# A change to a kernel

A Trainium2 kernel in Tile. Each change is traced through the code before it is run; then its result is given, and at the end why.

## The inputs

From the reference program:

~~~python
D_MODEL = 1024
BATCH = 1
SEQ = 256
DEPTH = 2
MIX_WIDTH = D_MODEL
POOL_WIDTH = D_MODEL // 2
POOL_WINDOWS = (2, 4, 8, 16)
POOL_GROUPS = len(POOL_WINDOWS)
POOL_GC = POOL_WIDTH // POOL_GROUPS
HEAD_DIM = 64
NSA_HEADS = (MIX_WIDTH - POOL_WIDTH) // HEAD_DIM
KV_GROUPS = 2
HEADS_PER_GROUP = NSA_HEADS // KV_GROUPS
N_BRANCH = 3
CMP_LEN = 32
CMP_STRIDE = 16
SEL_LEN = 64
SEL_TOPN = 16
WINDOW = 512
Q_BLOCK = 128
D_FF = 4 * D_MODEL
ROPE_THETA = 10000.0
EPS = 1e-6
NEG = -1e30
FORCED_SCORE = 1e4
Q_COLS = NSA_HEADS * HEAD_DIM
KV_COLS = KV_GROUPS * HEAD_DIM
GATE_COLS = NSA_HEADS * N_BRANCH
IN_COLS = POOL_WIDTH + Q_COLS + 2 * N_BRANCH * KV_COLS + GATE_COLS
kernel_name = "hybrid_pool_nsa_adaln_trunk"
_drawn_inputs = setup_inputs
def setup_inputs(seed: int = 0) -> dict:
    key = jax.random.key(seed)
    ks = jax.random.split(key, 20)
    f32 = jnp.float32
    L, D = DEPTH, D_MODEL
    nrm = lambda k, shape, s: jax.random.normal(k, shape, f32) * s
    return {
        "x": nrm(ks[0], (BATCH, SEQ, D), 1.0),
        "c": nrm(ks[1], (BATCH, D), 1.0),
        "w_mod": nrm(ks[2], (L, D, 6 * D), 0.5 * D ** -0.5),
        "b_mod": nrm(ks[3], (L, 6 * D), 0.01),
        "norm1": 1.0 + nrm(ks[4], (L, D), 0.05),
        "norm2": 1.0 + nrm(ks[5], (L, D), 0.05),
        "w_in": nrm(ks[6], (L, D, IN_COLS), D ** -0.5),
        "pool_w": nrm(ks[7], (L, POOL_GROUPS, POOL_GC, POOL_GC), POOL_GC ** -0.5),
        "pool_scale": 0.5 + nrm(ks[8], (L, POOL_WIDTH), 0.1),
        "q_norm": 1.0 + nrm(ks[9], (L, HEAD_DIM), 0.05),
        "k_norm": 1.0 + nrm(ks[10], (L, N_BRANCH, HEAD_DIM), 0.05),
        "cmp_pe": nrm(ks[11], (L, 2, CMP_LEN, HEAD_DIM), 0.5),
        "cmp_w1": nrm(ks[12], (L, 2, CMP_LEN * HEAD_DIM, HEAD_DIM), (CMP_LEN * HEAD_DIM) ** -0.5),
        "cmp_w2": nrm(ks[13], (L, 2, HEAD_DIM, HEAD_DIM), HEAD_DIM ** -0.5),
        "w_out": nrm(ks[14], (L, MIX_WIDTH, D), MIX_WIDTH ** -0.5),
        "w_ff1": nrm(ks[15], (L, D, D_FF), D ** -0.5),
        "w_ff2": nrm(ks[16], (L, D_FF, D), D_FF ** -0.5),
    }
def setup_inputs(seed=0):
    import zlib
    import numpy as np
    out = dict(_drawn_inputs(seed))
    spreads = {}
    factors = {'norm1': 6.2, 'q_norm': 8.0, 'k_norm': 8.0}
    for name, (base, spread) in spreads.items():
        noise = np.random.default_rng([zlib.crc32(name.encode()), seed]).standard_normal(out[name].shape)
        drawn = base * np.exp(spread * noise) if base else spread * noise
        out[name] = __import__('jax').numpy.asarray(drawn.astype(out[name].dtype))
    for name, factor in factors.items():
        out[name] = (out[name] * factor).astype(out[name].dtype)
    return out
~~~

## The kernel

This version passes the check below. Lines that stand in the diff are not repeated here, as marked.

~~~python
import math
from contextlib import ExitStack
import numpy as np
import concourse.bass as bass
import concourse.tile as tile
from concourse import mybir
from concourse._compat import with_exitstack
F32 = mybir.dt.float32
F32R = mybir.dt.float32r
BF16 = mybir.dt.bfloat16
AF = mybir.ActivationFunctionType
ALU = mybir.AluOpType
AX = mybir.AxisListType
L, D, S, P = 2, 1024, 256, 128
NT = S // P
KD = D // P
DFF = 4096
KF = DFF // P
# ... lines 19 to 29 stand in the diff
    return ap.bitcast(F32)
@with_exitstack
def trunk(ctx: ExitStack, tc: tile.TileContext, ins, out):
    nc = tc.nc
    V, A, G, T, SP = nc.vector, nc.scalar, nc.gpsimd, nc.tensor, nc.sync
    const = ctx.enter_context(tc.tile_pool(name="const", bufs=1))
    state = ctx.enter_context(tc.tile_pool(name="state", bufs=1))
    wraw = ctx.enter_context(tc.tile_pool(name="wraw", bufs=6))
    wsp = ctx.enter_context(tc.tile_pool(name="wsp", bufs=5))
    small = ctx.enter_context(tc.tile_pool(name="small", bufs=2))
    ps = ctx.enter_context(tc.tile_pool(name="ps", bufs=2, space=bass.MemoryType.PSUM))
    def bank(tag, bufs, name):
        return ps.tile([P, 512], F32, tag=tag, bufs=bufs, name=name)
    def acc_bank(name):
        return bank("acc", 2, name)
    def s_bank(name):
        return bank("s", 4, name)
    def t_bank(name):
        return bank("t", 2, name)
    ident = const.tile([P, P], F32, name="ident")
    SP.dma_start(ident, ins["ident"])
    ccol = const.tile([P, KD], F32, name="ccol")
    SP.dma_start(ccol, ins["c"])
    vec = const.tile([P, L, NV], F32, name="vec")
    SP.dma_start(vec, ins["vec"])
    xT = state.tile([P, KD, S], F32, name="xT")
    SP.dma_start(xT, ins["x"])
    ones = const.tile([P, 2], F32, name="ones")
    V.memset(ones, 1.0)
    mhalf = const.tile([P, 12], F32, name="mhalf")
    V.memset(mhalf, -0.5)
    ce = const.tile([P, KD], F32, name="ce")
    A.activation(ce, ccol, AF.Exp, scale=-1.0)
    V.tensor_scalar(ce, ce, 1.0, None, op0=ALU.add)
    V.reciprocal(ce, ce)
    V.tensor_mul(ce, ce, ccol)
    cb = const.tile([P, D], F32, name="cb")
    for h in range(2):
        pc = t_bank("pc")
        for k in range(4):
            T.matmul(pc[:, k * P:(k + 1) * P], ce[:, 4 * h + k:4 * h + k + 1].to_broadcast([P, P]), ident,
                     start=True, stop=True)
        A.copy(cb[:, h * 512:(h + 1) * 512], pc)
    mod = const.tile([P, L, 48], F32, name="mod")
    def mod_block(l, b):
        w = wraw.tile([P, NA], F32, tag="raw", name="wm")
        SP.dma_start(w[:, :D], ins["w_mod"][l, b])
        V.scalar_tensor_tensor(w[:, :D], w[:, :D], 1.0, cb, op0=ALU.mult, op1=ALU.mult,
                               accum_out=mod[:, l, b:b + 1])
# ... lines 79 to 86 stand in the diff
        hi = wsp.tile([P, NA], F32R, tag="hi", name="hi")
        lo = wsp.tile([P, NA], F32R, tag="lo", name="lo")
        A.copy(hi[:, :n], w[:, :n])
        V.tensor_tensor(lo[:, :n], w[:, :n], raw(hi[:, :n]), op=ALU.subtract)
        return hi[:, :n], lo[:, :n]
    def mm3(o, lhs, rhs, start, stop, **kw):
        T.matmul(o, lhs[0], rhs[0], start=start, stop=False, **kw)
        T.matmul(o, lhs[0], rhs[1], start=False, stop=False, **kw)
        T.matmul(o, lhs[1], rhs[0], start=False, stop=stop, **kw)
    def sumsq_chunk(acc, k):
        sq = small.tile([P, S], F32, tag="sq", name="sq")
        A.activation(sq, xT[:, k], AF.Square)
        if k == 0:
            G.tensor_copy(acc, sq)
        elif k < KD - 1:
            G.tensor_add(acc, acc, sq)
        return sq
    def rnorm(acc, sq):
        pss = t_bank("pss")
        for t in range(NT):
            ts = slice(t * P, (t + 1) * P)
            T.matmul(pss[:, 2 * t:2 * t + 2], acc[:, ts], ones, start=True, stop=False)
            T.matmul(pss[:, 2 * t:2 * t + 2], sq[:, ts], ones, start=False, stop=True)
        v = small.tile([P, 2], F32, tag="v", name="v")
        V.tensor_scalar(v, pss[:, 0:4:2], 1.0 / D, EPS, op0=ALU.mult, op1=ALU.add)
        r = small.tile([P, 2], F32, tag="r", name="r")
        G.tensor_tensor(r, v, mhalf[:, :2], op=ALU.pow)
        pr = t_bank("pr")
        for t in range(NT):
            T.matmul(pr[:, t * P:(t + 1) * P], r[:, t:t + 1].to_broadcast([P, P]), ident, start=True, stop=True)
# ... lines 117 to 134 stand in the diff
        sq = sumsq_chunk(acc0, k)
    rb = rnorm(acc0, sq)
    late = {}
    def late_consts():
# ... lines 139 to 145 stand in the diff
        late["identb"] = const.tile([P, P], BF16, name="identb")
# ... lines 147 to 176 stand in the diff
            ca = rp.tile([P, NT, 3, HD], F32, name="ca")
            sb = rp.tile([P, NT, 3, HD], F32, name="sb")
            for t in range(NT):
                for tab, src, go in ((ca, cosT, 0), (sb, sinT, 3)):
                    G.tensor_mul(tab[:, t], src[:, t], gain[:, l, go:go + 3])
            def by_type(a):
                return ((a[:, :8].unsqueeze(1), 0, 1, 8), (a[:, 8:].rearrange("p (y h) d -> p y h d", y=2), 1, 2, 2))
            def mul_tab(o, a, tab, c):
# ... lines 185 to 211 stand in the diff
                            sb[:, t], slice(32 * h, 32 * h + 32))
# ... lines 213 to 239 stand in the diff
            SP.dma_start(w2, ins["cmp_w2"][l])
# ... lines 241 to 250 stand in the diff
            for m in range(16):
                T.matmul(ph[:, :62], w1[:, m], tb[:, m], start=(m == 0), stop=(m == 15))
            cx = ap.tile([P, 30], F32, name="cx")
            for kv in range(2):
                hs = slice(kv * HD, (kv + 1) * HD)
                V.tensor_copy(cx[hs], ph[hs, 30 * kv:30 * kv + 30])
                V.tensor_scalar(cx[hs], cx[hs], ph[hs, 60 + kv:61 + kv], None, op0=ALU.add)
            cy = ap.tile([P, 30], F32, name="cy")
            A.activation(cy, cx, AF.Exp, scale=-1.0)
            V.tensor_scalar(cy, cy, 1.0, None, op0=ALU.add)
            V.reciprocal(cy, cy)
            V.tensor_mul(cy, cy, cx)
            pkv = t_bank("pkv")
            T.matmul(pkv[:30, :P], cy, w2, start=True, stop=True)
            kv_s = ap.tile([30, 2, HD], F32, name="kvs")
            V.tensor_copy(kv_s, pkv[:30, :P].rearrange("p (a d) -> p a d", a=2))
            kq = ap.tile([30, HD], F32, name="kq")
            kss = ap.tile([30, 1], F32, name="kss")
            A.activation(kq, kv_s[:, 0], AF.Square, accum_out=kss)
            V.tensor_scalar(kss, kss, 1.0 / HD, EPS, op0=ALU.mult, op1=ALU.add)
            krs = ap.tile([30, 1], F32, name="krs")
            G.tensor_tensor(krs, kss, mhalf[:30, :1], op=ALU.pow)
            ck = ap.tile([30, 2, HD], F32, name="ck")
            V.tensor_mul(ck, late["cmpc"], late["cmpg"][:, l])
            kn = ap.tile([30, HD], F32, name="kn")
            V.tensor_scalar(kn, kv_s[:, 0], krs, None, op0=ALU.mult)
            kr = ap.tile([30, HD], F32, name="kr")
            for h in range(2):
                V.tensor_mul(kr[:, 32 * h:32 * h + 32], kn[:, 32 - 32 * h:64 - 32 * h], ck[:, 1, 32 * h:32 * h + 32])
            V.tensor_mul(kn, kn, ck[:, 0])
            V.tensor_add(kn, kn, kr)
            kbd = ap.tile([30, 2, HD], F32, name="kbd")
            for g in range(2):
                V.tensor_scalar(kbd[:, g], kn, late["half"][:, g:g + 1], None, op0=ALU.mult)
            pkc = t_bank("pkc")
            T.transpose(pkc[:, :30], kbd.rearrange("p g d -> p (g d)"), ident[:30, :30])
            kcT = ap.tile([P, 30], F32, name="kcT")
            V.tensor_copy(kcT, pkc[:, :30])
            pv = t_bank("pv")
            T.matmul(pv[:120, :HD], late["rep"], kv_s[:, 1], start=True, stop=True)
            vrep = ap.tile([120, HD], F32, name="vrep")
            V.tensor_copy(vrep, pv[:120, :HD])
            bv = ap.tile([120, 8, HD], F32, name="bv")
            V.tensor_mul(bv, vrep.unsqueeze(1).to_broadcast([120, 8, HD]),
                         late["bmask"].unsqueeze(2).to_broadcast([120, 8, HD]))
            oc = []
            for t in range(NT):
                pc = t_bank("psc")
                for j in range(4):
                    T.matmul(pc[:, 30 * j:30 * j + 30], qT[:, j, t * P:(t + 1) * P], kcT, start=True, stop=True)
                sc = ab.tile([P, 8, NCMP], F32, tag="sc", name="sc")
                V.tensor_add(sc, pc[:, :120].rearrange("p (h n) -> p h n", n=NCMP),
                             late["cmask"][:, t, 0].unsqueeze(1).to_broadcast([P, 8, NCMP]))
                mx = ab.tile([P, 8], F32, tag="mx", name="mx")
                V.tensor_reduce(mx, sc, axis=AX.X, op=ALU.max)
                V.tensor_sub(sc, sc, mx.unsqueeze(2).to_broadcast([P, 8, NCMP]))
                A.activation(sc, sc, AF.Exp)
                sm = ab.tile([P, 8], F32, tag="sm", name="sm")
                V.tensor_reduce(sm, sc, axis=AX.X, op=ALU.add)
                V.reciprocal(sm, sm)
                V.tensor_mul(sm, sm, gate[:, t, 0:8])
                V.tensor_mul(sc, sc, sm.unsqueeze(2).to_broadcast([P, 8, NCMP]))
                V.tensor_mul(sc, sc, late["cmask"][:, t, 1].unsqueeze(1).to_broadcast([P, 8, NCMP]))
                pt = t_bank("pct")
                T.transpose(pt[:120, :P], sc.rearrange("p h n -> p (h n)"), ident)
                pT = ab.tile([120, P], F32, tag="pcT", name="pcT")
                V.tensor_copy(pT, pt[:120, :P])
                po = t_bank("poc")
                T.matmul(po, pT, bv.rearrange("p h d -> p (h d)"), start=True, stop=True)
                o = ap.tile([P, 512], F32, name=f"oc{t}")
                A.copy(o, po)
                oc.append(o)
            def attend(t):
                po = [s_bank(f"po{b}") for b in range(2)]
                nk = t + 1
                sums = ap.tile([P, 2, 8], F32, name=f"sums{t}")
                for j in range(4):
                    for g in range(2):
                        hd = 2 * j + g
                        gs = slice(g * HD, (g + 1) * HD)
                        sc = s_bank("sc")
                        n = nk * P
                        s3 = sc[:, :2 * n].rearrange("p (b k) -> p b k", b=2)
                        for kb in range(nk):
                            ks = slice(kb * P, (kb + 1) * P)
                            T.matmul(s3[:, :, ks], qT[gs, j, t * P:(t + 1) * P], kT[gs, :, ks],
                                     start=True, stop=kb < t)
                        T.matmul(s3[:, :, t * P:], late["identb"],
                                 late["diagb"].unsqueeze(1).to_broadcast([P, 2, P]), start=False, stop=True)
                        nm = ab.tile([P, 2], F32, tag="nm", bufs=3, name="nm")
                        V.tensor_reduce(nm, s3, axis=AX.X, op=ALU.max, negate=True)
                        p = ab.tile([P, 2, S], F32, tag="p", bufs=3, name="p")
                        for b in range(2):
                            A.activation(p[:, b, :n], s3[:, b], AF.Exp, bias=nm[:, b:b + 1],
                                         accum_out=sums[:, b, hd:hd + 1])
                        pt = t_bank("pt")
                        for b in range(2):
                            for kb in range(nk):
                                i = b * nk + kb
                                T.transpose(pt[:, i * P:(i + 1) * P], p[:, b, kb * P:(kb + 1) * P], ident)
                        pT = ab.tile([P, 4, P], F32, tag="pT", bufs=3, name="pT")
# ... lines 352 to 360 stand in the diff
                for b in range(2):
                    tmp = ab.tile([P, 8, HD], F32, tag="ot", name="ot")
                    V.tensor_mul(tmp, po[b].rearrange("p (h d) -> p h d", d=HD),
                                 co[:, b].unsqueeze(2).to_broadcast([P, 8, HD]))
                    V.tensor_add(oc[t], oc[t], tmp.rearrange("p h d -> p (h d)"))
                pt = t_bank("pot")
                for j in range(4):
# ... lines 368 to 404 stand in the diff
                    for n2 in range(2):
                        n = 2 * nb + n2
# ... lines 407 to 444 stand in the diff
                    hi, lo = load_split(ins["w_ff2"][l, n, b], D)
                    for k in range(8):
                        ws = slice(k * P, (k + 1) * P)
# ... lines 448 to 466 stand in the diff
    inv = f(10000.0) ** (-np.arange(half, dtype=f) * f(2.0) / f(HD))
    def rot(pos):
        ang = pos.astype(f)[:, None] * inv[None, :]
        c, s = np.cos(ang), np.sin(ang)
        return np.concatenate([c, c], 1).astype(f), np.concatenate([-s, s], 1).astype(f)
    c, s = rot(np.arange(S))
    scale = f(1.0 / math.sqrt(HD))
    by_tok = lambda a: np.ascontiguousarray(a.reshape(NT, P, *a.shape[1:]).swapaxes(0, 1))
    cos = by_tok(np.stack([c * scale, c, c], 1))
    sin = by_tok(np.stack([s * scale, s, s], 1))
    end = np.arange(NCMP) * 16 + 31
    cc, cs = rot(end)
    cmpc = np.tile(np.stack([cc, cs], 1), (2, 1, 1))
    vis = end[None, :] <= np.arange(S)[:, None]
    cmask = by_tok(np.stack([np.where(vis, 0, NEG), vis], 1).astype(f))
    diag = np.where(np.arange(P)[None, :] <= np.arange(P)[:, None], 0, NEG).astype(f)
    hf = np.zeros((30, 2), f)
    hf[:15, 0] = 1
    hf[15:, 1] = 1
# ... lines 486 to 492 stand in the diff
    i = {k: np.asarray(v) for k, v in i.items()}
    o = {}
    o["x"] = i["x"][0].T.reshape(KD, P, S).swapaxes(0, 1)
    o["c"] = i["c"][0].reshape(KD, P).T
    order = [1, 0, 2, 4, 3, 5]
    wm = i["w_mod"].reshape(L, D, 6, KD, P)[:, :, order]
    o["w_mod"] = wm.transpose(0, 2, 3, 4, 1).reshape(L, 48, P, D)
    bm = i["b_mod"].reshape(L, 6, KD, P)[:, order].reshape(L, 48, P)
    o["vec"] = np.concatenate([bm, i["norm1"].reshape(L, KD, P), i["norm2"].reshape(L, KD, P),
                               i["pool_scale"].reshape(L, 4, P)], 1).transpose(2, 0, 1)
    w = i["w_in"]
    u, q, kv, gt = w[..., :512], w[..., 512:1024], w[..., 1024:1792], w[..., 1792:]
    q = q.reshape(L, D, 2, 4, HD).swapaxes(2, 3).reshape(L, D, 512)
    kv = kv.reshape(L, D, 2, 3, P)
    gt = gt.reshape(L, D, 2, 4, 3).transpose(0, 1, 4, 3, 2).reshape(L, D, 24)
    o["w_a"] = np.concatenate([q, kv[:, :, 0, 1], kv[:, :, 0, 2], kv[:, :, 1, 1], kv[:, :, 1, 2], gt],
                              -1).reshape(L, KD, P, NA)
    wb = np.concatenate([u, kv[:, :, 0, 0], kv[:, :, 1, 0]], -1)
    o["w_b"] = wb.reshape(L, KD, P, 6, P).transpose(0, 3, 2, 1, 4).reshape(L, 6, P, D)
    o["pool_w"] = i["pool_w"].transpose(0, 2, 1, 3)
    sw = lambda a: np.concatenate([a[..., 32:], a[..., :32]], -1)
    g = np.concatenate([i["q_norm"][:, None], i["k_norm"][:, 1:]], 1)
    g = np.concatenate([g, sw(g)], 1)
    o["gain"] = np.broadcast_to(g[None], (P, L, 6, HD))
    kc = i["k_norm"][:, 0]
    o["cmpg"] = np.broadcast_to(np.stack([kc, sw(kc)], 1)[None], (30, L, 2, HD))
    w1 = i["cmp_w1"].reshape(L, 2, 16, P, HD)
    o["cmp_w1"] = w1.transpose(0, 3, 2, 1, 4).reshape(L, P, 16, P)
    w2 = np.zeros((L, 2, HD, 2, HD), i["cmp_w2"].dtype)
    for a in range(2):
        w2[:, a, :, a] = i["cmp_w2"][:, a]
    o["cmp_w2"] = w2.reshape(L, P, P)
    o["cmp_pe"] = i["cmp_pe"].reshape(L, 2, 16, P).transpose(0, 3, 2, 1)
    wo = i["w_out"]
    nsa = wo[:, 512:].reshape(L, 2, 4, HD, D).swapaxes(1, 2).reshape(L, 512, D)
    wo = np.concatenate([wo[:, :512], nsa], 1).reshape(L, 2, 4, P, 4, 2, P)
    o["w_out"] = wo.transpose(0, 1, 4, 3, 2, 5, 6).reshape(L, 2, 4, P, D)
    o["w_ff1"] = i["w_ff1"].reshape(L, KD, P, KF, P).transpose(0, 3, 2, 1, 4).reshape(L, KF, P, D)
    o["w_ff2"] = i["w_ff2"].reshape(L, 4, 8, P, KD, P).transpose(0, 4, 1, 3, 2, 5).reshape(L, KD, 4, P, D)
    return o
def kernel(**inputs):
    import concourse.bacc as _bacc
    from concourse.bass_utils import run_bass_kernel_spmd as _run
    nc = _bacc.Bacc("TRN2", target_bir_lowering=False, num_devices=1)
    arrays, args = {}, {}
    for name, a in {**_layout(inputs), **_tables()}.items():
        a = np.ascontiguousarray(a)
        arrays[f"in_{name}"] = a
        args[name] = nc.dram_tensor(f"in_{name}", a.shape, mybir.dt.from_np(a.dtype), kind="ExternalInput").ap()
    out = nc.dram_tensor("out_0", (P, KD, S), F32, kind="ExternalOutput").ap()
    with tile.TileContext(nc) as tc:
        trunk(tc, args, out)
    r = _run(nc, [arrays], core_ids=[0])
    got = r.results[0]["out_0"]
    return np.ascontiguousarray(np.asarray(got).transpose(2, 1, 0).reshape(1, S, D))
~~~

## The check

Each version is built for the chip and then run in the instruction-level simulator with its race detector on. The run must end, and the outputs must be finite and agree with the reference within bounds. A version can fail by a data race, a semaphore race, a deadlock, NaN or inf, wrong values, a read of memory that it has not written, or a refusal by the build. The simulator fills memory that was never written with NaN and refuses most reads of bytes that still belong to an earlier tile. Tile gives a tile its slot at its first write; tiles of one tag take their slots in the order in which the code first writes them, while other ready work may be reordered; a deadlock over slots is found when the kernel is built.

## Change 1, to the kernel above

~~~diff
--- before.py
+++ after.py
@@ -19,11 +19,12 @@
 HD = 64
 NCMP = 15
 NA = 1048
-AG = (350, 350, 348)
+AG = (512, 256, 280)
 EPS = 1e-6
 NEG = -1e30
 WINDOWS = (2, 4, 8, 16)
 PAD = 16
+EARLY_FF = 4
 NV = 48 + 8 + 8 + 4
 O_SC1, O_SH1, O_G1, O_SC2, O_SH2, O_G2 = 0, 8, 16, 24, 32, 40
 def raw(ap):
@@ -79,8 +80,9 @@
     def mod_bias(l, o, n):
         V.tensor_add(mod[:, l, o:o + n], mod[:, l, o:o + n], vec[:, l, o:o + n])
     def mod_scale(l, o, n, norm_o):
-        V.scalar_tensor_tensor(mod[:, l, o:o + n], mod[:, l, o:o + n], 1.0, vec[:, l, norm_o:norm_o + n],
-                               op0=ALU.add, op1=ALU.mult)
+        m = mod[:, l, o:o + n]
+        V.scalar_tensor_tensor(m, m, 1.0, vec[:, l, o:o + n], op0=ALU.add, op1=ALU.add)
+        V.tensor_mul(m, m, vec[:, l, norm_o:norm_o + n])
     def load_split(src, n):
         w = wraw.tile([P, NA], F32, tag="raw", name="w")
         SP.dma_start(w[:, :n], src)
@@ -117,18 +119,31 @@
         rb = small.tile([P, S], F32, tag="rb", name="rb")
         A.copy(rb, pr[:, :S])
         return rb
-    def modulate(l, rb, k, o_sc, o_sh):
-        t = small.tile([P, S], F32, tag="mt", name="mt")
-        V.tensor_mul(t, xT[:, k], rb)
-        f = small.tile([P, S], F32, tag="mf", name="mf")
-        V.tensor_scalar(f, t, mod[:, l, o_sc + k:o_sc + k + 1], mod[:, l, o_sh + k:o_sh + k + 1],
-                        op0=ALU.mult, op1=ALU.add)
-        A.copy(hT[0][:, k], f)
-        V.tensor_tensor(hT[1][:, k], f, raw(hT[0][:, k]), op=ALU.subtract)
-    hT = [state.tile([P, KD, S], F32R, name=f"h{i}") for i in range(2)]
-    yT = [state.tile([P, KD, S], F32R, name=f"y{i}") for i in range(2)]
-    def hpair(k, sl=slice(0, S)):
-        return hT[0][:, k, sl], hT[1][:, k, sl]
+    H0, H1 = ([state.tile([P, KD, S + 2], F32R, name=f"h{b}{i}") for i in range(2)] for b in range(2))
+    def pair(h, k, sl=slice(0, S)):
+        return h[0][:, k, sl], h[1][:, k, sl]
+    def modulate(h, l, rb, k, o_sc, o_sh, spare=False):
+        t = small.tile([P, S], F32, tag="mt", bufs=3, name="mt")
+        sc = mod[:, l, o_sc + k:o_sc + k + 1]
+        if spare:
+            G.tensor_mul(t, xT[:, k], rb)
+            A.activation(t, t, AF.Copy, scale=sc)
+        else:
+            V.scalar_tensor_tensor(t, xT[:, k], sc, rb, op0=ALU.mult, op1=ALU.mult)
+        sh = mod[:, l, o_sh + k:o_sh + k + 1]
+        hi, lo = pair(h, k)
+        A.activation(hi, t, AF.Identity, bias=sh)
+        V.scalar_tensor_tensor(lo, t, sh, raw(hi), op0=ALU.add, op1=ALU.subtract)
+    def scaled(h, l, k, o_sc):
+        sc = mod[:, l, o_sc + k:o_sc + k + 1]
+        hi, lo = pair(h, k)
+        A.activation(hi, xT[:, k], AF.Copy, scale=sc)
+        V.scalar_tensor_tensor(lo, xT[:, k], sc, raw(hi), op0=ALU.mult, op1=ALU.subtract)
+    def shift_cols(h, l, o_sh):
+        sh = mod[:, l, o_sh:o_sh + KD].unsqueeze(2).to_broadcast([P, KD, 2])
+        hi, lo = h[0][:, :, S:], h[1][:, :, S:]
+        V.tensor_copy(hi, sh)
+        V.tensor_tensor(lo, sh, raw(hi), op=ALU.subtract)
     acc0 = state.tile([P, S], F32, name="accq")
     sq = None
     for k in range(KD):
@@ -139,7 +154,7 @@
         for n, shape in (("cos", [P, NT, 3, HD]), ("sin", [P, NT, 3, HD]), ("gain", [P, L, 6, HD]),
                          ("cmpc", [30, 2, HD]), ("cmpg", [30, L, 2, HD]), ("cmask", [P, NT, 2, NCMP]),
                          ("diag", [P, P]), ("half", [30, 2]), ("rep", [30, 120]), ("bmask", [120, 8]),
-                         ("icount", [P, 4, S])):
+                         ("icount", [P, 4, PAD])):
             t = const.tile(shape, F32, name=n)
             SP.dma_start(t, ins[n])
             late[n] = t
@@ -147,30 +162,57 @@
         V.tensor_copy(late["identb"], ident)
         late["diagb"] = const.tile([P, P], BF16, name="diagb")
         V.tensor_copy(late["diagb"], late["diag"])
+    def project(h, l, n, cols):
+        hi, lo = load_split(ins["w_b"][l, n], D)
+        acc = acc_bank("pb")
+        for k in range(KD):
+            ws = slice(k * P, (k + 1) * P)
+            mm3(acc[:, :cols], (hi[:, ws], lo[:, ws]), pair(h, k, slice(0, cols)), k == 0, k == KD - 1)
+        return acc
+    def norm_late(src, rb, o):
+        t = small.tile([P, S], F32, tag="mt", bufs=3, name="nl")
+        V.tensor_mul(t, src[:, :S], rb)
+        A.activation(o, t, AF.Identity, bias=src[:, S:S + 1])
     for l in range(L):
+        first = l == 0
+        att = ExitStack()
+        ap = att.enter_context(tc.tile_pool(name=f"att{l}", bufs=1))
+        u = ap.tile([P, 4, PAD + S], F32, name="u")
+        G.memset(u[:, :, :PAD], 0.0)
+        kvT = ap.tile([P, 2, S], F32, name="kvT")
+        early = []
+        if not first:
+            rb = rnorm(acc0, sq)
+            for n, o in ((4, kvT[:, 0]), (5, kvT[:, 1]), (3, u[:, 3, PAD:])):
+                acc = project(H0, l, n, S + 2)
+                r0 = ap.tile([P, S + 2], F32, name=f"early{n}")
+                A.copy(r0, acc[:, :S + 2])
+                early.append((r0, o))
+            for k in range(KD):
+                modulate(H1, l, rb, k, O_SC1, O_SH1)
+            for r0, o in early:
+                norm_late(r0, rb, o)
         pa = {}
         for t in range(NT):
             for g in range(3):
                 pa[t, g] = s_bank("pa") if 3 * t + g < 4 else acc_bank("pa")
         for k in range(KD):
-            if l == 0:
+            if first:
                 mod_block(l, O_SC1 + k)
+                mod_scale(l, O_SC1 + k, 1, 48 + k)
                 mod_block(l, O_SH1 + k)
-                mod_bias(l, O_SC1 + k, 1)
                 mod_bias(l, O_SH1 + k, 1)
-                mod_scale(l, O_SC1 + k, 1, 48 + k)
-            modulate(l, rb, k, O_SC1, O_SH1)
+                modulate(H1, l, rb, k, O_SC1, O_SH1, spare=True)
             hi, lo = load_split(ins["w_a"][l, k], NA)
             for t in range(NT):
                 c0 = 0
                 for g, n in enumerate(AG):
-                    mm3(pa[t, g][:, :n], hpair(k, slice(t * P, (t + 1) * P)),
+                    mm3(pa[t, g][:, :n], pair(H1, k, slice(t * P, (t + 1) * P)),
                         (hi[:, c0:c0 + n], lo[:, c0:c0 + n]), k == 0, k == KD - 1)
                     c0 += n
-        if l == 0:
+        if first:
             late_consts()
-        with ExitStack() as att:
-            ap = att.enter_context(tc.tile_pool(name=f"att{l}", bufs=1))
+        with att:
             cosT, sinT, gain = late["cos"], late["sin"], late["gain"]
             rope = ExitStack()
             rp = rope.enter_context(tc.tile_pool(name=f"rope{l}", bufs=1))
@@ -185,27 +227,24 @@
                 for (oo, t0, ny, nh), (aa, *_) in zip(by_type(o), by_type(a)):
                     tt = tab[:, t0:t0 + ny, c].unsqueeze(2)
                     V.tensor_mul(oo, aa, tt.to_broadcast([P, ny, nh, tt.shape[-1]]))
-            qkv, qT, kT = [], None, None
             qT = ap.tile([P, 4, S], F32, name="qT")
             kT = ap.tile([P, 2, S], F32, name="kT")
             gate = ap.tile([P, NT, 24], F32, name="gate")
+            vs = []
+            heads = lambda a: a.rearrange("p (h d) -> p h d", d=HD)
             for t in range(NT):
-                x = ap.tile([P, NA], F32, name=f"qkv{t}")
-                qkv.append(x)
-                c0 = 0
-                for g, n in enumerate(AG):
-                    A.copy(x[:, c0:c0 + n], pa[t, g][:, :n])
-                    c0 += n
-                sq = rp.tile([P, 768], F32, tag="w0", bufs=2, name="sqk")
-                A.activation(sq, x[:, :768], AF.Square)
+                pq, pk, pv = (pa[t, g] for g in range(3))
+                sq = rp.tile([P, 12, HD], F32, tag="w0", bufs=2, name="sqk")
+                A.activation(sq[:, :8], heads(pq), AF.Square)
+                A.activation(sq[:, 8:], heads(pk[:, :256]), AF.Square)
                 ss = rp.tile([P, 12], F32, tag="ss", bufs=2, name="ss")
-                V.tensor_reduce(ss, sq.rearrange("p (h d) -> p h d", d=HD), axis=AX.X, op=ALU.add)
+                V.tensor_reduce(ss, sq, axis=AX.X, op=ALU.add)
                 V.tensor_scalar(ss, ss, 1.0 / HD, EPS, op0=ALU.mult, op1=ALU.add)
                 rs = rp.tile([P, 12], F32, tag="rs", bufs=2, name="rs")
                 G.tensor_tensor(rs, ss, mhalf, op=ALU.pow)
                 n1 = rp.tile([P, 12, HD], F32, tag="w1", bufs=2, name="n1")
-                V.tensor_mul(n1, x[:, :768].rearrange("p (h d) -> p h d", d=HD),
-                             rs.unsqueeze(2).to_broadcast([P, 12, HD]))
+                V.tensor_mul(n1[:, :8], heads(pq), rs[:, :8].unsqueeze(2).to_broadcast([P, 8, HD]))
+                V.tensor_mul(n1[:, 8:], heads(pk[:, :256]), rs[:, 8:].unsqueeze(2).to_broadcast([P, 4, HD]))
                 n2 = rp.tile([P, 12, HD], F32, tag="w0", bufs=2, name="n2")
                 for h in range(2):
                     mul_tab(n2[:, :, 32 * h:32 * h + 32], n1[:, :, 32 - 32 * h:64 - 32 * h],
@@ -213,27 +252,23 @@
                 mul_tab(n1, n1, ca[:, t], slice(0, HD))
                 V.tensor_add(n1, n1, n2)
                 nf = n1.rearrange("p h d -> p (h d)")
-                pq = t_bank("pq")
+                tq = t_bank("tq")
                 for j in range(4):
-                    T.transpose(pq[:, j * P:(j + 1) * P], nf[:, j * P:(j + 1) * P], ident)
-                V.tensor_copy(qT[:, :, t * P:(t + 1) * P], pq.rearrange("p (j s) -> p j s", j=4))
-                pk = t_bank("pk")
+                    T.transpose(tq[:, j * P:(j + 1) * P], nf[:, j * P:(j + 1) * P], ident)
+                A.copy(qT[:, :, t * P:(t + 1) * P], tq.rearrange("p (j s) -> p j s", j=4))
+                tk = t_bank("tk")
                 for j in range(2):
-                    T.transpose(pk[:, j * P:(j + 1) * P], nf[:, (4 + j) * P:(5 + j) * P], ident)
-                V.tensor_copy(kT[:, :, t * P:(t + 1) * P], pk[:, :256].rearrange("p (j s) -> p j s", j=2))
+                    T.transpose(tk[:, j * P:(j + 1) * P], nf[:, (4 + j) * P:(5 + j) * P], ident)
+                A.copy(kT[:, :, t * P:(t + 1) * P], tk[:, :256].rearrange("p (j s) -> p j s", j=2))
+                v = ap.tile([P, 256], F32, name=f"v{t}")
+                A.copy(v, pv[:, :256])
+                vs.append(v)
                 ge = rp.tile([P, 24], F32, tag="ge", bufs=2, name="ge")
-                A.activation(ge, x[:, 1024:1048], AF.Exp, scale=-1.0)
+                A.activation(ge, pv[:, 256:280], AF.Exp, scale=-1.0)
                 V.tensor_scalar(ge, ge, 1.0, None, op0=ALU.add)
                 V.reciprocal(gate[:, t], ge)
             rope.close()
             ab = att.enter_context(tc.tile_pool(name=f"atb{l}", bufs=2))
-            def proj_b(n):
-                hi, lo = load_split(ins["w_b"][l, n], D)
-                acc = acc_bank("pb")
-                for k in range(KD):
-                    ws = slice(k * P, (k + 1) * P)
-                    mm3(acc[:, :S], (hi[:, ws], lo[:, ws]), hpair(k), k == 0, k == KD - 1)
-                return acc
             w1 = ap.tile([P, 16, P], F32, name="w1")
             SP.dma_start(w1, ins["cmp_w1"][l])
             w2 = ap.tile([P, P], F32, name="w2")
@@ -241,10 +276,11 @@
             tb = ap.tile([P, 16, 62], F32, name="tb")
             SP.dma_start(tb[:, :, 60:62], ins["cmp_pe"][l])
             for kv in range(2):
-                acc = proj_b(4 + kv)
+                if first:
+                    A.copy(kvT[:, kv], project(H1, l, 4 + kv, S)[:, :S])
                 for g in range(2):
                     for par in range(2):
-                        src = acc[g * HD:(g + 1) * HD, par:par + 1]
+                        src = kvT[g * HD:(g + 1) * HD, kv, par:par + 1]
                         src = bass.AP(tensor=src.tensor, offset=src.offset, ap=[src.ap[0], [2, 16], [16, NCMP]])
                         A.copy(tb[par * HD:(par + 1) * HD, :, 30 * kv + 15 * g:30 * kv + 15 * g + 15], src)
             ph = t_bank("ph")
@@ -352,9 +388,9 @@
                         A.copy(pT[:, :2 * nk].rearrange("p a q -> p (a q)"), pt[:, :2 * n])
                         for b in range(2):
                             for kb in range(nk):
-                                v0 = 768 + P * b + HD * g
+                                v0 = P * b + HD * g
                                 T.matmul(po[b][:, hd * HD:(hd + 1) * HD], pT[:, b * nk + kb],
-                                         qkv[kb][:, v0:v0 + HD], start=(kb == 0), stop=(kb == nk - 1))
+                                         vs[kb][:, v0:v0 + HD], start=(kb == 0), stop=(kb == nk - 1))
                 co = ab.tile([P, 2, 8], F32, tag="co", name="co")
                 V.reciprocal(co, sums)
                 V.tensor_mul(co, co, gate[:, t, 8:24].rearrange("p (b h) -> p b h", b=2))
@@ -368,37 +404,43 @@
                     T.transpose(pt[:, j * P:(j + 1) * P], oc[t][:, j * P:(j + 1) * P], ident)
                 p3 = pt.rearrange("p (j s) -> p j s", j=4)
                 ts = slice(t * P, (t + 1) * P)
-                A.copy(yT[0][:, 4:8, ts], p3)
-                V.tensor_tensor(yT[1][:, 4:8, ts], p3, raw(yT[0][:, 4:8, ts]), op=ALU.subtract)
+                A.copy(H0[0][:, 4:8, ts], p3)
+                V.tensor_tensor(H0[1][:, 4:8, ts], p3, raw(H0[0][:, 4:8, ts]), op=ALU.subtract)
             attend(0)
-            for k in range(KD):
-                mod_block(l, O_G1 + k) if l == 0 else None
+            if first:
+                for k in range(KD):
+                    mod_block(l, O_G1 + k)
+                mod_bias(l, O_G1, KD)
             attend(1)
             pw = ap.tile([P, 4, P], F32, name="pw")
             SP.dma_start(pw, ins["pool_w"][l])
-            u = ap.tile([P, 4, PAD + S], F32, name="u")
-            G.memset(u[:, :, :PAD], 0.0)
-            for g in range(4):
-                acc = proj_b(g)
-                A.copy(u[:, g, PAD:], acc[:, :S])
-            w = [ap.tile([P, 4, PAD + S], F32, name=f"win{i}") for i in range(2)]
-            src, n = u, PAD + S
-            for lev in range(4):
-                d = 1 << lev
-                dst = w[lev % 2]
-                lo_c = 2 * d - 1
-                G.tensor_add(dst[:, lev:, lo_c:], src[:, lev:, lo_c:], src[:, lev:, lo_c - d:n - d])
-                pooled = dst[:, lev, PAD:]
-                G.tensor_mul(pooled, pooled, late["icount"][:, lev])
-                G.tensor_sub(pooled, pooled, u[:, lev, PAD:])
+            for g in (3, 2, 1, 0):
+                ug = u[:, g]
+                if first or g < 3:
+                    A.copy(ug[:, PAD:], project(H1, l, g, S)[:, :S])
+                src = ug
+                for lev in range(g + 1):
+                    d = 1 << lev
+                    dst = ap.tile([P, PAD + S], F32, tag=f"win{lev % 2}", bufs=2, name="win")
+                    lo_c = 2 * d - 1
+                    G.tensor_add(dst[:, lo_c:], src[:, lo_c:], src[:, lo_c - d:PAD + S - d])
+                    src = dst
+                pooled = src[:, PAD:]
+                G.tensor_mul(pooled[:, :PAD], pooled[:, :PAD], late["icount"][:, g])
+                G.tensor_sub(pooled[:, :PAD], pooled[:, :PAD], ug[:, PAD:2 * PAD])
+                V.scalar_tensor_tensor(pooled[:, PAD:], pooled[:, PAD:], 1.0 / WINDOWS[g], ug[:, 2 * PAD:],
+                                       op0=ALU.mult, op1=ALU.subtract)
                 acc = acc_bank("py")
-                T.matmul(acc[:, :S], pw[:, lev], pooled, start=True, stop=True)
-                psc = vec[:, l, 64 + lev:65 + lev]
-                A.activation(yT[0][:, lev], acc[:, :S], AF.Copy, scale=psc)
-                V.scalar_tensor_tensor(yT[1][:, lev], acc[:, :S], psc, raw(yT[0][:, lev]),
-                                       op0=ALU.mult, op1=ALU.subtract)
-                src = dst
-            mod_bias(l, O_G1, 8)
+                T.matmul(acc[:, :S], pw[:, g], pooled, start=True, stop=True)
+                psc = vec[:, l, 64 + g:65 + g]
+                hi, lo = pair(H0, g)
+                A.activation(hi, acc[:, :S], AF.Copy, scale=psc)
+                V.scalar_tensor_tensor(lo, acc[:, :S], psc, raw(hi), op0=ALU.mult, op1=ALU.subtract)
+            if first:
+                for k in range(16):
+                    mod_block(l, O_SC2 + k)
+                mod_scale(l, O_SC2, KD, 56)
+                mod_bias(l, O_SH2, KD)
             for half in range(2):
                 for nb in range(4):
                     hi, lo = load_split(ins["w_out"][l, half, nb], D)
@@ -407,38 +449,49 @@
                         acc = acc_bank("pout")
                         for k in range(4):
                             ws = slice((k * 2 + n2) * P, (k * 2 + n2 + 1) * P)
-                            mm3(acc[:, :S], (hi[:, ws], lo[:, ws]),
-                                (yT[0][:, 4 * half + k], yT[1][:, 4 * half + k]), k == 0, k == 3)
+                            mm3(acc[:, :S], (hi[:, ws], lo[:, ws]), pair(H0, 4 * half + k), k == 0, k == 3)
                         V.scalar_tensor_tensor(xT[:, n], acc[:, :S], mod[:, l, O_G1 + n:O_G1 + n + 1], xT[:, n],
                                                op0=ALU.mult, op1=ALU.add)
                         if half:
+                            scaled(H1, l, n, O_SC2)
                             sq = sumsq_chunk(acc0, n)
-            if l == 0:
-                for k in range(16):
-                    mod_block(l, O_SC2 + k)
-            mod_bias(l, O_SC2, 16)
-            mod_scale(l, O_SC2, 8, 56)
+            shift_cols(H1, l, O_SH2)
         with ExitStack() as ff:
             fp = ff.enter_context(tc.tile_pool(name=f"ff{l}", bufs=1))
             fb = ff.enter_context(tc.tile_pool(name=f"fb{l}", bufs=2))
             aT = [fp.tile([P, KF, S], F32R, name=f"a{i}") for i in range(2)]
             rb = rnorm(acc0, sq)
             for k in range(KD):
-                modulate(l, rb, k, O_SC2, O_SH2)
+                modulate(H0, l, rb, k, O_SC2, O_SH2)
             for f in range(KF):
                 hi, lo = load_split(ins["w_ff1"][l, f], D)
                 acc = acc_bank("pf")
+                cols = S + 2 if f < EARLY_FF else S
                 for k in range(KD):
                     ws = slice(k * P, (k + 1) * P)
-                    mm3(acc[:, :S], (hi[:, ws], lo[:, ws]), hpair(k), k == 0, k == KD - 1)
-                r = fb.tile([P, S], F32, tag="r", name="r")
-                A.activation(r, acc[:, :S], AF.Relu)
+                    mm3(acc[:, :cols], (hi[:, ws], lo[:, ws]), pair(H1 if f < EARLY_FF else H0, k, slice(0, cols)),
+                        k == 0, k == KD - 1)
+                r = fb.tile([P, S], F32, tag="r", bufs=3, name="r")
+                if f < EARLY_FF:
+                    b = fb.tile([P, 1], F32, tag="b", name="b")
+                    V.tensor_copy(b, acc[:, S:S + 1])
+                    V.tensor_mul(r, acc[:, :S], rb)
+                    A.activation(r, r, AF.Relu, bias=b)
+                else:
+                    A.activation(r, acc[:, :S], AF.Relu)
                 V.tensor_mul(r, r, r)
                 A.copy(aT[0][:, f], r)
                 V.tensor_tensor(aT[1][:, f], r, raw(aT[0][:, f]), op=ALU.subtract)
-                if f % 4 == 3:
+                if first and f % 4 == 3:
                     mod_block(l, O_G2 + f // 4)
-            mod_bias(l, O_G2, 8)
+                elif l + 1 < L and f % 2:
+                    mod_block(l + 1, f // 2)
+            if first:
+                mod_bias(l, O_G2, KD)
+            if l + 1 < L:
+                mod_scale(l + 1, O_SC1, KD, 48)
+                mod_bias(l + 1, O_SH1, KD)
+                shift_cols(H0, l + 1, O_SH1)
             for n in range(KD):
                 acc = acc_bank("pg")
                 for b in range(4):
@@ -448,19 +501,19 @@
                         f = 8 * b + k
                         mm3(acc[:, :S], (hi[:, ws], lo[:, ws]), (aT[0][:, f], aT[1][:, f]), f == 0, f == KF - 1)
                     if l + 1 < L:
-                        mod_block(l + 1, 4 * n + b)
+                        mod_block(l + 1, 16 + 4 * n + b)
                 V.scalar_tensor_tensor(xT[:, n], acc[:, :S], mod[:, l, O_G2 + n:O_G2 + n + 1], xT[:, n],
                                        op0=ALU.mult, op1=ALU.add)
                 if l + 1 < L:
+                    scaled(H0, l + 1, n, O_SC1)
                     sq = sumsq_chunk(acc0, n)
                 else:
                     SP.dma_start(out[:, n], xT[:, n])
             if l + 1 < L:
-                for b in range(32, 40):
-                    mod_block(l + 1, b)
-                mod_bias(l + 1, O_SC1, 16)
-                mod_scale(l + 1, O_SC1, 8, 48)
-                rb = rnorm(acc0, sq)
+                mod_bias(l + 1, O_G1, KD)
+                mod_scale(l + 1, O_SC2, KD, 56)
+                mod_bias(l + 1, O_SH2, KD)
+                mod_bias(l + 1, O_G2, KD)
 def _tables():
     f = np.float32
     half = HD // 2
@@ -486,7 +539,7 @@
     rep = np.tile(np.eye(30, dtype=f), (1, 4))
     bmask = np.kron(np.eye(8, dtype=f), np.ones((15, 1), f))
     cnt = np.minimum(np.arange(S)[None, :] + 1, np.array(WINDOWS)[:, None]).astype(f)
-    icount = np.broadcast_to((f(1) / cnt)[None], (P, 4, S))
+    icount = np.broadcast_to((f(1) / cnt[:, :PAD])[None], (P, 4, PAD))
     return dict(cos=cos, sin=sin, cmpc=cmpc, cmask=cmask, diag=diag, half=hf, rep=rep, bmask=bmask,
                 icount=icount, ident=np.eye(P, dtype=f))
 def _layout(i):
~~~

### Trace

1. The hunks in order.
 - Constants: `AG` becomes (512, 256, 280), `EARLY_FF = 4`.
 - `mod_scale`: now folds in the bias `vec[:, l, o:o+n]`, in two VectorE operations on `mod`.
 - `hT`/`yT` become `H0`, `H1`, four F32R tiles of [128, 8, 258]. `modulate` gains `h` and `spare`; `scaled` and `shift_cols` are new; tag `mt` has 3 slots.
 - `icount` shrinks to 16 columns. `project` and `norm_late` are new, and the `att` pool opens earlier.
 - Layer head: layer 1 projects n = 4, 5, 3 from `H0` before its norm is applied.
 - The rope loop reads `pa` banks directly; `vs` replaces `qkv`. `tb` is filled from `kvT`.
 - The pool loop runs per group with tags `win0`/`win1`. `mod_block` for SC2/SH2 of layer 0 moves ahead of w_out.
 - w_out writes `H1` by `scaled`; FF1 uses `H1` for f < 4 and `H0` after.
 - The calls that fill `mod` for layer 1 are rearranged, and the table `icount` is cut.

2. `AG`: 512+256+280 = 1048 = `NA`. 512 fp32 is exactly 2 KiB, one bank. Columns are q 0..511, k 512..767, v 768..1023, gates 1024..1047. So `pv[:, :256]` is v and `pv[:, 256:280]` is the gates; `v0 = P * b + HD * g` indexes the new `v` tile from 0. The ranges fit.

3. `mod_scale` against its old form: formerly bias, then (m+1)*norm; now (m+1+bias)*norm. It is the same provided no `mod_bias` remains on scale ranges. The calls left are SH1, G1, SH2, G2 only. No double bias.

4. `modulate`: the plain path gives t = x*sc*rb, hi = round(t+sh), lo = (t+sh)-hi. The spare path multiplies on GpSimd from SBUF `xT` and `rb`; `rb` is an `A.copy` out of PSUM, so GpSimd touches no PSUM. Per-partition scale and bias are operands that ScalarE takes, as the Trainium skill's page on ScalarE says of ACTIVATE. Legal.

5. Do `scaled` and the extra columns give the same algebra? FF1 with f < 4 forms W·(x*sc) in columns 0..255 and W·sh in 256..257, then `acc*rb`, then Relu with bias `b` = column 256. That equals relu(W·(x*sc*rb+sh)). 258 columns lie in one bank. `norm_late` does the same with `src[:, S:S + 1]`. Columns S: are written by `shift_cols` before each reader: H1 ahead of FF1, H0 near the end of layer 0.

6. Buffer lifetimes. In layer 0, `H0` holds the mixer output, read by w_out, then `modulate(H0, ...)` overwrites it, and FF1 f=4..31 reads it; `scaled(H0, l + 1, ...)` comes after every FF1 matmul in program order. `H1` is last read by `project` before `scaled(H1, ...)`. Tile tracks these as write-after-read dependencies, so the tile accesses order them.

7. PSUM slots. In layer 1 the three `project` calls take acc slots, each freed after `A.copy(r0, ...)`; then `pa` takes four s and two acc banks. Those are released in the rope loop, before the next `project`. The rope loop's transposes use the t tag. No cycle over slots appears.

8. Pool windows, group 3: lev 0..3, lo_c = 1, 3, 7, 15; each read begins at lo_c-d = 0, 1, 3, 7, where the level before began writing. The last starts at 15 < `PAD` = 16, so `src[:, PAD:]` is written. Group 0 uses one level. Columns past the first 16 use 1/WINDOWS[g], right since counts saturate at 16. `u[:, :, :PAD]` is memset for both layers; `u[:, 3, PAD:]` in layer 1 comes from `norm_late`. Clean.

9. Space: the state tiles grow by only 256 bytes, `icount` loses 3840, `att` drops two 4192-byte `qkv` tiles and the large windows. The `fb` pool gains one 1 KiB `r` slot and a tiny `b`. Growth is small.

10. Now who writes `mod` for each layer. Layer 0: SC1 and SH1 per k, G1 8 blocks between the attends, SC2 and SH2 by `O_SC2 + k` for 16, G2 by f % 4 == 3, f//4 = 0..7. All 48 are written.

11. Layer 1: FF2 in layer 0 calls `mod_block(l + 1, 16 + 4 * n + b)`, n = 0..7, b = 0..3, giving 16..47. Blocks 0..15 must come from the FF1 loop:
 `if first and f % 4 == 3: mod_block(l, O_G2 + f // 4)`
 `elif l + 1 < L and f % 2: mod_block(l + 1, f // 2)`.
 With L = 2, `l + 1 < L` holds only at l = 0, where `first` is true as well. Trips: f=0 neither; f=1 elif, block 0; f=2 neither; f=3 takes the `if`, so the elif is skipped and block 1 is not computed; f=5 gives 2; f=7 skips 3; f=17 gives 8; f=19 skips 9; f=29 gives 14; f=31 skips 15.
 So only the eight even blocks of 0..15 are written.

12. Could another line write blocks 1, 3, ..., 15 of layer 1? The old range covered 0..39 through `4 * n + b` and `range(32, 40)`; both are gone. Layer 1's head runs `mod_block` only under `if first`. `mod = const.tile(...)` has no memset in the printed code. No writer exists.

13. First reader: `mod_scale(l + 1, O_SC1, KD, 48)` after FF1 in layer 0 reads `mod[:, 1, 0:8]`, of which columns 1, 3, 5, 7 were never written. `mod_bias(l + 1, O_SH1, KD)` then reads 9, 11, 13, 15 the same way. `mod` is a bufs=1 tile of the const pool, so its bytes belong to no earlier tile and carry the NaN fill. Without a stop at the read, `scaled(H0, 1, 1, O_SC1)` would carry it into the stream and the output.

14. Weighing. The missing eight blocks are certain on every schedule, since the trip logic is plain Python. No race, slot cycle or illegal operand turned up in the other places. The first event should be the VectorE read of unwritten `mod` columns in `mod_scale`; NaN is its consequence and the nearest alternative label. The forecast is a failure by a read of memory that was never written.

Verdict before the run: it reads memory that it has not written, or goes out of bounds (chance of passing: 3 in 100).

### Result

The version read memory that it had not written, or went out of bounds.

~~~text
RuntimeError: Attempt to read data for sbuf tensor mod_103 (id: 14) accessed memory that's partially uninitialized
~~~

## Trying a fix

Steps 11 to 13 found this fault: tensor `mod_103` is the tile `mod`, and "partially uninitialized" fits a range like `mod[:, 1, 0:8]` with its odd columns unwritten. The `elif` must become its own `if`, so that f = 3, 7, ..., 31 also write blocks 1, 3, ..., 15.

~~~diff
--- before.py
+++ after.py
@@ -485,5 +485,5 @@
                 if first and f % 4 == 3:
                     mod_block(l, O_G2 + f // 4)
-                elif l + 1 < L and f % 2:
+                if l + 1 < L and f % 2:
                     mod_block(l + 1, f // 2)
             if first:
~~~

At f = 3, 7, ..., 31 two `mod_block` calls run in a row; each takes a `raw` slot and frees it after one VectorE operation, so no slot cycle is expected. The remaining risk is layer 1, whose early projections and values the stopped run may not have reached. Chance of passing: 88 in 100.

The patched version passed the check.

The run confirms that the eight odd blocks were the fault and that no second one stood behind it in this check; the patched version was not run on a chip. The patch cures it, adds no ordering and gives up no part of the change. The missing blocks could also be filled by `mod_block(l + 1, b)` calls for b = 1, 3, ..., 15 just before `mod_scale(l + 1, O_SC1, KD, 48)`, under the same `l + 1 < L`; that form was not run.

## Why change 1 failed

The rule that decides the case is that no column of `mod` may be read before it is written; it comes from the message and the stated check. Before the change, layer 0's second matmul and the `range(32, 40)` loop filled layer 1's scale and shift columns under `l + 1 < L` alone, with no competing arm. On a chip (not run) the code shows harm as well: layer 1's scales and shifts would come from whatever those bytes hold.

The trace in hindsight. The forecast was right. Steps 11 and 12 decided it, and they hold: the trips traced by hand show the skipped odd blocks, and no other writer exists. Step 13's choice of first reader is likely, but the message does not name the instruction. The patched version keeps every other line, so the check accepts them together, including what steps 2 to 9 closed: `AG`, the deferred norm, slots and windows. That settles nothing about a chip. The verdict did not rest on left-out lines.

To carry over. When the filling of a table is redistributed over loops, list the indices each call really produces, branch by branch, and check that their union covers every column read; an `elif` loses each trip on which the arm above also fires.
